# Two-columns-per-step forward substitution for the 32×32 triangular block inverses in `gdn_blocks`

A Trainium2 kernel in Tile, reviewed for correctness before it was run.

## The reference

~~~python
import jax, jax.numpy as jnp
from jax import lax
import numpy as np
D_MODEL = 1024
BATCH = 1
SEQ = 1024
DEPTH = 1
D_MIX = D_MODEL
SB_HEAD_DIM = 64
SB_WIDTH = D_MIX // 2
SB_HEADS = SB_WIDTH // SB_HEAD_DIM
GDN_HEAD_DIM = 128
GDN_WIDTH = D_MIX - SB_WIDTH
GDN_HEADS = GDN_WIDTH // GDN_HEAD_DIM
CONV_WIDTH = 4
CHUNK = 64
BLOCK_Q = 128
EPS = 1e-6
IN_SPLITS = (SB_WIDTH, SB_WIDTH, SB_WIDTH, SB_WIDTH,
             GDN_WIDTH, GDN_WIDTH, GDN_WIDTH, GDN_WIDTH,
             GDN_HEADS, GDN_HEADS)
D_IN = sum(IN_SPLITS)
kernel_name = "hybrid_stickbreak_gated_deltanet_block"
def rmsnorm(x, w):
    x32 = x.astype(jnp.float32)
    y = x32 * lax.rsqrt(jnp.mean(x32 * x32, axis=-1, keepdims=True) + EPS)
    return (y * w.astype(jnp.float32)).astype(x.dtype)
def l2norm(x):
    x32 = x.astype(jnp.float32)
    return x32 * lax.rsqrt(jnp.sum(x32 * x32, axis=-1, keepdims=True) + EPS)
def causal_depthwise_conv(x, w):
    k_taps, t_len = w.shape[0], x.shape[1]
    xp = jnp.pad(x, ((0, 0), (k_taps - 1, 0), (0, 0)))
    out = xp[:, 0:t_len] * w[0]
    for i in range(1, k_taps):
        out = out + xp[:, i:i + t_len] * w[i]
    return out
def stick_breaking_attention(q, k, v):
    t_len, d = q.shape[2], q.shape[3]
    scale = float(1.0 / np.sqrt(d))
    outs = []
    for blk in range(t_len // BLOCK_Q):
        start, end = blk * BLOCK_Q, (blk + 1) * BLOCK_Q
        qb = q[:, :, start:end]
        kb, vb = k[:, :, :end], v[:, :, :end]
        z = jnp.einsum('bhqd,bhkd->bhqk', qb, kb).astype(jnp.float32) * scale
        t_idx = start + jnp.arange(BLOCK_Q)
        s_idx = jnp.arange(end)
        causal = s_idx[None, :] < t_idx[:, None]
        sp = jnp.where(causal, jax.nn.softplus(z), 0.0)
        tail = lax.cumsum(sp, axis=sp.ndim - 1, reverse=True) - sp
        attn = jnp.where(causal, jnp.exp(jax.nn.log_sigmoid(z) - tail), 0.0)
        outs.append(jnp.einsum('bhqk,bhkd->bhqd', attn.astype(v.dtype), vb))
    return jnp.concatenate(outs, axis=2)
def gated_delta_chunked(q, k, v, g, beta):
    out_dtype = v.dtype
    b, h, t_len, dk = q.shape
    dv = v.shape[-1]
    n_chunks = t_len // CHUNK
    q = q.astype(jnp.float32) * float(dk ** -0.5)
    k = k.astype(jnp.float32)
    v = v.astype(jnp.float32)
    resh = lambda a: a.reshape((b, h, n_chunks, CHUNK) + a.shape[3:])
    q, k, v, g, beta = resh(q), resh(k), resh(v), resh(g.astype(jnp.float32)), resh(beta.astype(jnp.float32))
    g = lax.cumsum(g, axis=g.ndim - 1)
    incl = jnp.tril(jnp.ones((CHUNK, CHUNK), dtype=bool))
    strict = jnp.tril(jnp.ones((CHUNK, CHUNK), dtype=bool), k=-1)
    decay = jnp.exp(jnp.where(incl, g[..., :, None] - g[..., None, :], -jnp.inf))
    k_beta = k * beta[..., None]
    v_beta = v * beta[..., None]
    a_mat = jnp.where(strict, jnp.einsum('bhnid,bhnjd->bhnij', k_beta, k) * decay, 0.0)
    eye = jnp.eye(CHUNK, dtype=jnp.float32)
    rhs = jnp.concatenate([v_beta, k_beta * jnp.exp(g)[..., None]], axis=-1)
    sol = lax.linalg.triangular_solve(a_mat + eye, rhs, left_side=True, lower=True,
                                      unit_diagonal=True)
    u, w = sol[..., :dv], sol[..., dv:]
    attn_intra = jnp.where(incl, jnp.einsum('bhnid,bhnjd->bhnij', q, k) * decay, 0.0)
    def step(state, inp):
        q_c, k_c, u_c, w_c, g_c, a_c = inp
        v_new = u_c - jnp.einsum('bhcd,bhde->bhce', w_c, state)
        o_c = jnp.einsum('bhcd,bhde->bhce', q_c * jnp.exp(g_c)[..., None], state) \
            + jnp.einsum('bhij,bhje->bhie', a_c, v_new)
        g_last = g_c[..., -1]
        state = state * jnp.exp(g_last)[..., None, None] + jnp.einsum(
            'bhcd,bhce->bhde', k_c * jnp.exp(g_last[..., None] - g_c)[..., None], v_new)
        return state, o_c
    mv = lambda a: jnp.moveaxis(a, 2, 0)
    state0 = jnp.zeros((b, h, dk, dv), dtype=jnp.float32)
    _, o = lax.scan(step, state0, (mv(q), mv(k), mv(u), mv(w), mv(g), mv(attn_intra)))
    o = jnp.moveaxis(o, 0, 2).reshape(b, h, t_len, dv)
    return o.astype(out_dtype)
def setup_inputs(seed: int = 0) -> dict:
    key = jax.random.key(seed)
    ks = jax.random.split(key, 10)
    f32 = jnp.float32
    x = jax.random.normal(ks[0], (BATCH, SEQ, D_MODEL), f32)
    norm1_w = 1.0 + 0.02 * jax.random.normal(ks[1], (DEPTH, D_MODEL), f32)
    w_in = jax.random.normal(ks[2], (DEPTH, D_MODEL, D_IN), f32) * D_MODEL ** -0.5
    sb_norm_w = 1.0 + 0.02 * jax.random.normal(ks[3], (DEPTH, SB_HEAD_DIM), f32)
    gdn_conv_w = jax.random.normal(ks[4], (DEPTH, CONV_WIDTH, 3 * GDN_WIDTH), f32) * CONV_WIDTH ** -0.5
    gdn_A_log = jnp.log(jax.random.uniform(ks[5], (DEPTH, GDN_HEADS), f32, 1.0, 16.0))
    dt = jnp.exp(jax.random.uniform(ks[6], (DEPTH, GDN_HEADS), f32, float(np.log(1e-3)), float(np.log(1e-1))))
    gdn_dt_bias = dt + jnp.log(-jnp.expm1(-dt))
    gdn_norm_w = 1.0 + 0.02 * jax.random.normal(ks[7], (DEPTH, GDN_HEAD_DIM), f32)
    w_out = jax.random.normal(ks[8], (DEPTH, D_MIX, D_MODEL), f32) * D_MIX ** -0.5
    final_norm_w = 1.0 + 0.02 * jax.random.normal(ks[9], (D_MODEL,), f32)
    return {"x": x, "norm1_w": norm1_w, "w_in": w_in, "sb_norm_w": sb_norm_w,
            "gdn_conv_w": gdn_conv_w, "gdn_A_log": gdn_A_log, "gdn_dt_bias": gdn_dt_bias,
            "gdn_norm_w": gdn_norm_w, "w_out": w_out, "final_norm_w": final_norm_w}
def reference(x, norm1_w, w_in, sb_norm_w, gdn_conv_w, gdn_A_log, gdn_dt_bias,
              gdn_norm_w, w_out, final_norm_w):
    b, t_len, _ = x.shape
    split_idx = [int(s) for s in np.cumsum(IN_SPLITS)[:-1]]
    to_heads = lambda a, n, d: a.reshape(b, t_len, n, d).transpose(0, 2, 1, 3)
    for layer in range(DEPTH):
        h = rmsnorm(x, norm1_w[layer])
        proj = jnp.einsum('btd,de->bte', h, w_in[layer])
        sb_q, sb_k, sb_v, sb_z, g_q, g_k, g_v, g_z, g_b, g_a = jnp.split(proj, split_idx, axis=-1)
        o_sb = stick_breaking_attention(to_heads(sb_q, SB_HEADS, SB_HEAD_DIM),
                                        to_heads(sb_k, SB_HEADS, SB_HEAD_DIM),
                                        to_heads(sb_v, SB_HEADS, SB_HEAD_DIM))
        o_sb = rmsnorm(o_sb.transpose(0, 2, 1, 3), sb_norm_w[layer]).reshape(b, t_len, SB_WIDTH)
        o_sb = o_sb * jax.nn.silu(sb_z)
        qkv = jax.nn.silu(causal_depthwise_conv(jnp.concatenate([g_q, g_k, g_v], axis=-1),
                                                gdn_conv_w[layer]))
        gq, gk, gv = jnp.split(qkv, 3, axis=-1)
        gq = l2norm(to_heads(gq, GDN_HEADS, GDN_HEAD_DIM)).astype(x.dtype)
        gk = l2norm(to_heads(gk, GDN_HEADS, GDN_HEAD_DIM)).astype(x.dtype)
        gv = to_heads(gv, GDN_HEADS, GDN_HEAD_DIM)
        beta = jax.nn.sigmoid(g_b.astype(jnp.float32)).transpose(0, 2, 1)
        decay = (-jnp.exp(gdn_A_log[layer].astype(jnp.float32))
                 * jax.nn.softplus(g_a.astype(jnp.float32) + gdn_dt_bias[layer].astype(jnp.float32)))
        decay = decay.transpose(0, 2, 1)
        o_gdn = gated_delta_chunked(gq, gk, gv, decay, beta)
        o_gdn = rmsnorm(o_gdn.transpose(0, 2, 1, 3), gdn_norm_w[layer]).reshape(b, t_len, GDN_WIDTH)
        o_gdn = o_gdn * jax.nn.silu(g_z)
        mixed = jnp.concatenate([o_sb, o_gdn], axis=-1)
        x = x + jnp.einsum('bte,ed->btd', mixed, w_out[layer])
    return rmsnorm(x, final_norm_w)
_drawn_inputs = setup_inputs
def setup_inputs(seed=0):
    import zlib
    import numpy as np
    out = dict(_drawn_inputs(seed))
    spreads = {}
    factors = {'norm1_w': 3.154, 'sb_norm_w': 6.45, 'gdn_norm_w': 7.69, 'final_norm_w': 2.846}
    for name, (base, spread) in spreads.items():
        noise = np.random.default_rng([zlib.crc32(name.encode()), seed]).standard_normal(out[name].shape)
        drawn = base * np.exp(spread * noise) if base else spread * noise
        out[name] = __import__('jax').numpy.asarray(drawn.astype(out[name].dtype))
    for name, factor in factors.items():
        out[name] = (out[name] * factor).astype(out[name].dtype)
    return out
~~~

## The kernel before

This version passed the check below.

Parts that the change does not touch are left out, as marked.

~~~python
import heapq
from contextlib import ExitStack
import numpy as np
import concourse.bass as bass
import concourse.tile as tile
from concourse import mybir
from concourse.masks import make_identity
F32 = mybir.dt.float32
F32R = mybir.dt.float32r
I32 = mybir.dt.int32
AF = mybir.ActivationFunctionType
ALU = mybir.AluOpType
AX = mybir.AxisListType
P = 128
T = 1024
D = 1024
NB = T // P
NK = D // P
SBH = 8
SBD = 64
GH = 4
EPS = 1e-6
ORDER = "v0 k0 v1 G0 k1 G1 k2 G2 G3 k3 z0 z1 z2 z3 z4 z5 z6 z7".split()
WINDOWS = 6
OUT_WEIGHTS, DELTA, WEIGHTS, BANK, WINDOW, OUTPUT, RESULT, DECAYS = -1, 0, 2, 5, 10, 12, 20, 25
SAME = 130
HOPS = {"A": 145, "G": 75, "P": 197, "V": 130, "S": 900}
TO_PE = 70
PORT = 60
def _rsqrt(V, pool, y, a, n, tag):
    u = pool.tile([P, n], F32, tag=tag, name=tag) if pool else tag
    V.tensor_scalar(y.bitcast(I32), a.bitcast(I32), -0.5, float(0x5F3759DF), ALU.mult, ALU.add)
    for _ in range(3):
        V.scalar_tensor_tensor(u, y, -0.5, y, ALU.mult, ALU.mult)
        V.tensor_tensor(u, u, a, ALU.mult)
        r = V.scalar_tensor_tensor(y, u, 1.5, y, ALU.add, ALU.mult)
    return r
def _rsqrt1(V, y, a, h, u):
    V.tensor_scalar(y.bitcast(I32), a.bitcast(I32), -0.5, float(0x5F3759DF), ALU.mult, ALU.add)
    V.tensor_scalar(h, a, -0.5, None, ALU.mult)
    for _ in range(3):
        V.scalar_tensor_tensor(u, y, h, y, ALU.mult, ALU.mult)
        V.scalar_tensor_tensor(y, u, 1.5, y, ALU.add, ALU.mult)
class Op:
    def __init__(self, eng, ins, cost, prio, seq, table):
# ... lines 46 to 48 left out
class Region:
# ... lines 50 to 56 left out
    def ids(self, ap):
# ... lines 58 to 69 left out
        for s, n in dims:
            first = np.add.outer(first, s * np.arange(n)).ravel()
        return first if self.space == "SB" else first // 16
    def idle(self, now):
        return all(o.end is not None and o.end <= now for o in self.ops)
class Pool:
# ... lines 76 to 78 left out
    def tile(self, shape, dtype, name, tag=None, bufs=1, turn=False):
        if tag is None:
            t = self.pool.tile(shape, dtype, name=name)
        else:
            t = self.pool.tile(shape, dtype, tag=tag, bufs=bufs, name=name)
# ... lines 84 to 340 left out
def block(tc, xT_d, x_d, n1_d, wE_d, wQ_d, wC_d, conv_d, alog_d, dtb_d, mixw_d, wo_d, fnw_d, out_d):
    nc = tc.nc
    ck = Model({"V": nc.vector, "A": nc.scalar, "G": nc.gpsimd, "P": nc.tensor, "S": nc.sync})
    V, A, G, TE, S = ck.V, ck.A, ck.G, ck.P, ck.S
    with ExitStack() as top:
        top.enter_context(tc.manual_schedule(engines={mybir.EngineType.PE}))
        def open_pool(name, space="SB", ctx=top, before=(), **kw):
            if space != "SB":
                kw["space"] = getattr(bass.MemoryType, space)
            return Pool(ck, ctx.enter_context(tc.tile_pool(name=name, bufs=1, **kw)), space, before)
# ... lines 351 to 353 left out
        def pst(tag, bufs):
            return ps.tile([P, 512], F32, tag=tag, bufs=bufs, name=tag)
# ... lines 356 to 359 left out
        step = cst.tile([P, 512], F32, name="step")
        ident = step[:, 384:512]
        n1 = cst.tile([P, NK], F32, name="n1")
        conv = cst.tile([P, 12, 4], F32, name="conv")
        mixw = cst.tile([P, NK], F32, name="mixw")
        alog = cst.tile([P, GH], F32, name="alog")
        dtb = cst.tile([P, GH], F32, name="dtb")
        rstd = cst.tile([P, NB], F32, name="rstd")
        rs8 = cst.tile([P, NB], F32, name="rs8")
        ns8 = cst.tile([P, NB], F32, name="ns8")
        rbc = cst.tile([P, T], F32, name="rbc")
        make_identity(nc, ident)
        sel = cst.tile([P, P], F32, name="sel")
        V.memset(sel, 0.0)
        V.tensor_reduce(sel[:, 0:2], ident.rearrange("p (h d) -> p h d", h=2), AX.X, ALU.add)
        sst, rst, ust = [cst.tile([P, 16], F32, name=n) for n in ("sst", "rst", "ust")]
        V.memset(step[:, 0:384], 0.0)
        rsg = cst.tile([P, GH, NB], F32, name="rsg")
        ssg = cst.tile([P, GH, NB], F32, name="ssg")
        rkq = cst.tile([P, GH, 2, NB], F32, name="rkq")
        gsc = {n: cst.tile([P, GH, NB], F32, name=n) for n in ("beta", "cum", "eg", "neg", "egl", "kd")}
        qk_s = dr.tile([8, 2, P, T], F32R, name="qk_s")
        v_s = dr.tile([NB, P, SBH, 2, SBD], F32R, name="v_s")
        gate_s = dr.tile([NK, P, T], F32, name="gate_s")
        o_s = dr.tile([4, P, T], F32, name="o_s")
        ss_s = dr.tile([4, 4, 2, 256], F32, name="ss_s")
        rs_s = dr.tile([4, 4, 2, 256], F32, name="rs_s")
        og_s = dr.tile([NB, P, GH, P], F32, name="og_s")
        cum_s = dr.tile([2, GH, NB, P], F32, name="cum_s")
        dt_s = dr.tile([GH, 2, P, 4, P], F32, name="dt_s")
        xd0 = dr.tile([32, 32], F32, name="xd0")
# ... lines 391 to 394 left out
        xh = px.tile([P, NK, T], F32R, name="xh")
        xl = px.tile([P, NK, T], F32R, name="xl")
        s0_ctx = top.enter_context(ExitStack())
        s0 = open_pool("s0", ctx=s0_ctx)
        class Columns:
            def __init__(self, e):
                self.e, self.raw, self.hl = e, [], []
            def load(self):
                ck.prio, prio = WEIGHTS, ck.prio
                for u in range(2):
                    r = pr.tile([P, 512], F32, tag="wer", bufs=2, name="wer")
# ... lines 406 to 408 left out
            def split(self):
                ck.prio, prio = WEIGHTS, ck.prio
                r = self.raw[len(self.hl)]
                h = pr.tile([P, 4, P], F32R, tag="weh", bufs=3, name="weh")
                l = pr.tile([P, 4, P], F32R, tag="wel", bufs=3, name="wel")
# ... lines 414 to 422 left out
        def q_evac(pt, i, half):
            t = s0.tile([P, 2, 512], F32, tag="xr", bufs=8, name="xq")
# ... lines 425 to 429 left out
        for tag, bufs in (("kh", 1), ("kl", 1), ("q2", 1), ("v2a", 2), ("v2a", 2), ("cc", 2), ("cc", 2), ("sg7", 1)):
            chl.append(at_.tile([P, 2, 520], F32R, tag=tag, bufs=bufs, name="chl"))
        sm = at_.tile([P, 768], F32, tag="sg5", name="sm")
# ... lines 433 to 439 left out
        for k in range(NK):
            w = s0.tile([P, 512], F32, tag="wcr", bufs=6, name="wq")
            wh = s0.tile([P, 512], F32R, tag="wqh", bufs=2, name="wqh")
            wl = s0.tile([P, 512], F32R, tag="wql", bufs=2, name="wql")
            xr = s0.tile([P, T], F32, tag="xr", bufs=8, name="xr")
# ... lines 445 to 461 left out
        for b in range(NB):
            xr = s0.tile([P, T], F32, tag="xr", bufs=8, name="xr")
            S.dma_start(xr, x_d[b * P:(b + 1) * P, :])
            A.activation(xr, xr, AF.Square, accum_out=ssx[:, b:b + 1])
            wc = s0.tile([P, 520], F32, tag="wcr", bufs=6, name="wcr")
# ... lines 467 to 470 left out
        S.dma_start(mixw, mixw_d)
        V.tensor_scalar(ssx, ssx, 1.0 / D, EPS, ALU.mult, ALU.add)
        _rsqrt(V, None, rstd, ssx, NB, ux)
        V.tensor_scalar(rs8, rstd, 0.125, None, ALU.mult)
# ... lines 475 to 481 left out
        def v_evac(pt, b, col, h0):
            src = pt[:, col:col + 256].rearrange("p (h d) -> p h d", d=SBD)
            v2 = at_.tile([P, 4, 2, SBD], F32R, tag=("al", "ah")[b % 2], bufs=2, name="v2e")
# ... lines 485 to 489 left out
        def diagonal(dgp, g):
            dg = dgp[:, g % 2].rearrange("p (b t) -> p b t", b=2)
            V.tensor_tensor(dg, ident.unsqueeze(1).to_broadcast([P, 2, P]),
                            rstd[:, 2 * g:2 * g + 2].unsqueeze(2).to_broadcast([P, 2, P]), ALU.mult)
            return dg
        def row_scale(half, dgs):
# ... lines 496 to 503 left out
        xinv = [gd.tile([P, 4, P], F32, name=f"xinv{i}") for i in range(2)]
        w64 = gd.tile([64, 4, 64], F32, name="w64")
        edge = gd.tile([P, 3], F32, name="edge")
# ... lines 507 to 511 left out
        def values(part):
            cs = slice(264 * part, 264 + 256 * part)
            n = 264 - 8 * part
            for b in range(NB):
                if part == 0 and 4 < b < 7:
                    row_scale(b - 5, dgs)
                if part == 0 and 4 <= b < 6:
                    dgp = at_.tile([P, 2, 256], F32, tag="sg3", name="dg")
# ... lines 520 to 535 left out
        def decays(me):
            n32 = GH * NB
            V.tensor_tensor(xg, ga[:, :, 4:8].rearrange("p c h -> p h c"), dtb.unsqueeze(2).to_broadcast([P, GH, NB]), ALU.add)
            V.scalar_tensor_tensor(ab, xg, -1.0, xg, ALU.mult, ALU.max)
            A.activation(ug, ab, AF.Exp, scale=-1.0)
            A.activation(ea, alog, AF.Exp)
            V.tensor_scalar(y1, ug, 2.0, None, ALU.add)
            V.reciprocal(y1, y1)
            V.tensor_tensor(y1, y1, ug, ALU.mult)
            V.tensor_tensor(y2, y1, y1, ALU.mult)
            V.tensor_scalar(hn, y2, 1.0 / 17.0, 1.0 / 15.0, ALU.mult, ALU.add)
            for c in (13.0, 11.0, 9.0, 7.0, 5.0, 3.0, 1.0):
                V.tensor_tensor(hn, hn, y2, ALU.mult)
                V.tensor_scalar(hn, hn, 1.0 / c, None, ALU.add)
            V.tensor_tensor(hn, hn, y1, ALU.mult)
            V.tensor_scalar(xg, xg, 0.0, None, ALU.max)
            V.scalar_tensor_tensor(hn, hn, 2.0, xg, ALU.mult, ALU.add)
            r = V.scalar_tensor_tensor(hn, hn, -1.0, ea.unsqueeze(2).to_broadcast([P, GH, NB]), ALU.mult, ALU.mult)
            hf = hn.rearrange("p h c -> p (h c)")
            yield r
# ... lines 556 to 571 left out
            cs = at_.tile([P, 2 * P], F32, tag="al", bufs=2, name="cs")
# ... lines 573 to 576 left out
            for h in range(GH):
                for g in range(2):
                    hc = slice(4 * g, 4 * g + 4)
                    dt = gd.tile([P, 4, P], F32, tag=("at", "nkv")[g], bufs=3, turn=True, name="dt")
                    S.dma_start(dt, cum_s[0, h, hc].partition_broadcast(P))
                    G.tensor_tensor(dt, dt, cum[:, h, hc].unsqueeze(2).to_broadcast([P, 4, P]), ALU.subtract)
                    G.affine_select(dt, dt, pattern=[[0, 4], [1, P]], compare_op=ALU.is_ge, fill=-1e4, base=0, channel_multiplier=-1)
                    A.activation(dt, dt, AF.Exp)
# ... lines 585 to 589 left out
        def k_evac(i):
            def evac(pt, half):
                hs = slice(half * 512, (half + 1) * 512)
                lo = pr.tile([P, 512], F32R, tag="kt", bufs=2, name="kt")
                kt = lo.bitcast(F32)
                first(V.tensor_tensor, kt, pt, rbc[:, hs], ALU.mult)
                hi = pr.tile([P, 512], F32R, tag="sqh", bufs=1, name="sqh")
# ... lines 597 to 602 left out
        def z_evac(i):
            n = (i + 4) % NK
            def evac(pt, half):
                hs = slice(half * 512, (half + 1) * 512)
                zt = pr.tile([P, 512], F32, tag="kt", bufs=2, name="zt")
                first(V.tensor_tensor, zt, pt, rbc[:, hs], ALU.mult)
                zs = pr.tile([P, 512], F32, tag="sqh", bufs=1, name="zs")
# ... lines 610 to 616 left out
        def g_evac(h, kind):
            if kind == 1:
                gst[h] = dict(kq=[])
            if kind == 2:
                gst[h]["vt"] = gd.tile([P, NB, P], F32, tag="vt", name="vt")
            wv = conv[:, 4 * kind + h, :]
            def evac(pt, half):
                pre = gd.tile([P, 515], F32, tag="pre", bufs=2, name="pre")
# ... lines 625 to 633 left out
                for i in range(1, 4):
                    first(V.scalar_tensor_tensor, ac if i == 3 else pt, pre[:, i:i + 512], wv[:, i:i + 1], pt, ALU.mult, ALU.add)
                if kind == 1:
                    gst[h]["kq"].append(gd.tile([P, 4, 2, P], F32, tag="kq", bufs=5, name="kq"))
# ... lines 638 to 693 left out
                        h, l = cols.hl[k // 4]
                        mm3(pt, h[:, k % 4, :], l[:, k % 4, :], xh[:, k, hs], xl[:, k, hs], k == 0, k == NK - 1)
                        if k < NK - 1:
                            yield
                    if half == 0:
                        if name[0] == "G":
                            ev = g_evac(int(name[1]), int(name[2]))
                        else:
                            ev = {"k": k_evac, "z": z_evac}[name[0]](int(name[1]))
                    if half and name[0] == "G" and name[1] > "1":
                        yield lambda: f"c{2 * int(name[1]) - 4}" in flags
                    flags[name if half else name + ".0"] = ev(pt, half)
                    yield
                if nxt is None:
                    nxt = take()
                    if nxt is None and todo:
                        yield lambda: any(ok() for _, ok in todo)
                        nxt = take()
                    split(nxt, 2)
            flags["proj"] = True
        def until(name):
            yield lambda: name in flags
            yield flags[name]
        def delta_pre():
            yield lambda: "v0" in flags
            yield from decays(pre)
            for h in range(GH):
                yield from until(f"G{h}0")
                yield lambda: h < 2 or f"c{2 * h - 3}" in flags
                yield from gdn_norms(h)
                for g in range(2):
                    u = 2 * h + g
                    yield from until(f"G{h}2" if g else f"G{h}2.0")
                    yield lambda: (u < 2 or f"i{u - 2}" in flags) and (u < 3 or f"c{u - 3}" in flags)
                    yield from gdn_pre(h, g)
        def delta_blocks():
            for h in range(GH):
                yield lambda: h == 0 or f"i{2 * h - 1}" in flags
                yield from gdn_blocks(h)
                flags[f"b{h}"] = True
        def delta_solve():
            for h in range(GH):
                for g in range(2):
                    yield lambda: f"b{h}" in flags
                    yield from gdn_inv(h, g)
                    flags[f"i{2 * h + g}"] = True
        def delta_scan():
            for h in range(GH):
                for g in range(2):
                    u = 2 * h + g
                    yield lambda: f"i{u}" in flags
                    yield from until(f"q{u}")
                    yield from gdn_chain(h, g)
                    flags[f"c{u}"] = True
            rq = rkq[:, :, 1]
            t0 = gd.tile([P, GH, NB], F32, tag="yt", name="t0")
            V.tensor_tensor(t0, rq, rq, ALU.mult)
            V.scalar_tensor_tensor(ssg, ssg, 1.0 / (P * P), t0, ALU.mult, ALU.mult)
            V.tensor_scalar(ssg, ssg, EPS, None, ALU.add)
            fl = lambda t: t.rearrange("p h c -> p (h c)")
            _rsqrt(V, gd, fl(t0), fl(ssg), GH * NB, "tm")
            V.scalar_tensor_tensor(rsg, rq, P ** -0.5, t0, ALU.mult, ALU.mult)
            flags["g"] = True
        def gdn_norms(h):
            ss = gd.tile([P, 2, NB], F32, tag="ss", name="ss")
            kns = []
            for g in range(2):
                kq = gst[h]["kq"][g]
                kns.append(gd.tile([P, 4, P], F32, tag="kn", bufs=4, turn=True, name="kn"))
                for which in range(2):
                    tp = pz()
                    for j in range(4):
                        TE.transpose(tp[:, j * P:(j + 1) * P], kq[:, j, which, :], ident)
                    if which == 0:
                        A.activation(kns[g].rearrange("p c d -> p (c d)"), tp, AF.Copy)
                    for j in range(4):
                        js = tp[:, j * P:(j + 1) * P]
                        A.activation(js, js, AF.Square, accum_out=ss[:, which, 4 * g + j:4 * g + j + 1])
                    yield
            V.tensor_scalar(ss, ss, EPS, None, ALU.add)
            rr = rkq[:, h]
            _rsqrt(V, gd, rr.rearrange("p a c -> p (a c)"), ss.rearrange("p a c -> p (a c)"), 2 * NB, "rru")
            r2b = gd.tile([P, NB], F32, tag="r2b", bufs=2, turn=True, name="r2b")
            V.tensor_tensor(r2b, rr[:, 0, :], rr[:, 0, :], ALU.mult)
            V.tensor_tensor(r2b, r2b, gsc["beta"][:, h], ALU.mult)
            mr2b = gd.tile([P, NB], F32, tag="mr2b", name="mr2b")
            r = V.tensor_scalar(mr2b, r2b, -1.0, None, ALU.mult)
            nk = gd.tile([P, NB], F32, tag="nk", name="nk")
            V.tensor_tensor(nk, ss[:, 0, :], rr[:, 0, :], ALU.mult)
            r2k = gd.tile([P, NB], F32, tag="r2k", bufs=2, turn=True, name="r2k")
            V.tensor_tensor(r2k, r2b, gsc["kd"][:, h], ALU.mult)
            for g in range(2):
                cs = slice(4 * g, 4 * g + 4)
                gst[h, g] = dict(kn=kns[g], r2b=r2b[:, cs], mr2b=mr2b[:, cs], nk=nk[:, cs], r2k=r2k[:, cs])
            yield r
        def gdn_pre(h, g):
            st = gst[h, g]
            kq, vt = gst[h]["kq"][g], gst[h]["vt"]
            kn, nk, mr2b = st["kn"], st["nk"], st["mr2b"]
            cs = slice(4 * g, 4 * g + 4)
            dt = gd.tile([P, 4, P], F32, tag="dt", bufs=2, name="dt")
            S.dma_start(dt, dt_s[h, g])
            nkv = gd.tile([P, 4, P], F32, tag="nkv", bufs=3, turn=True, name="nkv")
            S.dma_start(nkv, cum_s[1, h, cs].partition_broadcast(P))
            nm = dt
            at = gd.tile([P, 4, P], F32, tag="at", bufs=3, turn=True, name="at")
            for i in range(2):
                gpt = pz()
                for j in range(2):
                    c = 2 * i + j
                    TE.matmul(gpt[:, j * 256:(j + 1) * 256], kq[:, c, 0, :], kq[:, c, :, :].rearrange("p a t -> p (a t)"),
                              start=True, stop=True)
                gv = gpt.rearrange("p (j a t) -> p j a t", j=2, a=2)
                V.tensor_tensor(at[:, 2 * i:2 * i + 2, :], gv[:, :, 1, :], dt[:, 2 * i:2 * i + 2, :], ALU.mult)
                for j in range(2):
                    c = 2 * i + j
                    r = V.scalar_tensor_tensor(nm[:, c, :], gpt[:, j * 256:j * 256 + P], mr2b[:, c:c + 1], dt[:, c, :], ALU.mult, ALU.mult)
                yield
            st.update(nkv=nkv, nm=nm, at=at)
            flags[f"p{2 * h + g}"] = r
            qg = kq[:, :, 1, :]
            r = G.tensor_tensor(qg, qg, nkv, ALU.mult)
            yield
            tp = pz()
            for j in range(4):
                TE.transpose(tp[:, j * P:(j + 1) * P], vt[:, 4 * g + j, :], ident)
            for j in range(4):
                A.activation(nkv[:, j, :], tp[:, j * P:(j + 1) * P], AF.Copy, scale=nk[:, j:j + 1])
            flags[f"q{2 * h + g}"] = r
            yield
        def gdn_blocks(h):
            bd = dr.tile([32, 32, 32], F32, tag="bd", bufs=2, name="bd")
            xd = dr.tile([32, 1024], F32, tag="xd", bufs=2, name="xd")
            xs = gd.tile([P, 8, 32], F32, tag="xs", name="xs")
            S.dma_start(xs.rearrange("p r i -> p (r i)"),
                        xd0.rearrange("(g r) i -> g (r i)", g=4).unsqueeze(0).to_broadcast([32, 4, 256]))
            for g in range(2):
                yield from until(f"p{2 * h + g}")
                nm = gst[h, g]["nm"]
                for b in range(4):
                    bs = slice(32 * b, 32 * b + 32)
                    S.dma_start(bd.rearrange("(c b) k i -> c b k i", b=4)[4 * g:4 * g + 4, b].rearrange("c k i -> k c i"), nm[bs, :, bs])
            br = gd.tile([P, 32, 32], F32, tag="br", name="br")
            bf = br.rearrange("p k i -> p (k i)")
            S.dma_start(bf[:, 0:992], bd.rearrange("n k i -> n (k i)")[:, 0:992].unsqueeze(1).to_broadcast([32, 4, 992]))
            V.memset(bf[:, 33:1024:33], 1.0)
            for i in range(1, 32):
                tm = gd.tile([P, 8, 32], F32, tag="tm", name="tm")
                V.tensor_tensor(tm[:, :, 0:i + 1], xs[:, :, 0:i + 1],
                                br[:, 0:i + 1, i].unsqueeze(1).to_broadcast([P, 8, i + 1]), ALU.mult)
                V.tensor_reduce(xs[:, :, i], tm[:, :, 0:i + 1], AX.X, ALU.add)
            S.dma_start(xd.rearrange("n (q f) -> (n q) f", q=4), xs.rearrange("p r i -> p (r i)"))
            xc = gd.tile([P, 8, 32], F32, tag="xc", name="xc")
            S.dma_start(xc, xd.rearrange("(c b) (r i) -> (b r) c i", b=4, i=32))
            wc = gd.tile([P, 8, 32], F32, tag="wc", name="wc")
            r = V.transpose(wc.rearrange("p c i -> p (c i)"), xc.rearrange("p c i -> p (c i)"))
            gst[h]["xc"], gst[h]["wc"] = xc, wc
            yield r
        def gdn_inv(h, g):
            st = gst[h, g]
            nm = st["nm"]
            X, W = xinv[g], w64
            quads = [slice(32 * q, 32 * q + 32) for q in range(4)]
            yield lambda: busy["inv"] == 0 and (h == 0 or f"c{2 * h + g - 2}" in flags)
            busy["inv"] = 1
            xc, wc = [gst[h][n][:, 4 * g:4 * g + 4] for n in ("xc", "wc")]
            A.activation(W[0:32, :, 0:32], wc[0:32], AF.Copy)
            A.activation(W[32:64, :, 32:64], wc[32:64], AF.Copy)
            for q in range(4):
                A.activation(X[quads[q], :, quads[q]], xc[quads[q]], AF.Copy)
            y1p = pz()
            yv = y1p[:, 0:P].rearrange("p (c i) -> p c i", c=4)
            for q in range(2):
                o = 64 * q
                for c in range(4):
                    TE.matmul(yv[o + 32:o + 64, c, :], nm[o:o + 32, c, o + 32:o + 64], wc[o:o + 32, c, :], start=True, stop=True)
            y1 = gd.tile([P, 4, 32], F32, tag="yt", name="y1")
            for q in range(2):
                o = 64 * q
                r = V.tensor_copy(y1[o + 32:o + 64], yv[o + 32:o + 64])
            yield r
            x1p = pz()
            xv = x1p[:, 0:P].rearrange("p (c i) -> p c i", c=4)
            for q in range(2):
                o = 64 * q
                for c in range(4):
                    TE.matmul(xv[o:o + 32, c, :], y1[o + 32:o + 64, c, :], xc[o + 32:o + 64, c, :], start=True, stop=True)
            for c in range(4):
                TE.matmul(xv[32:64, c, :], xc[32:64, c, :], y1[32:64, c, :], start=True, stop=True)
            r = V.tensor_copy(W[32:64, :, 0:32], xv[32:64])
            for q in range(2):
                o = 64 * q
                A.activation(X[o:o + 32, :, o + 32:o + 64], xv[o:o + 32], AF.Copy)
            yield r
            y2p = pz()
            yv2 = y2p[:, 0:256].rearrange("p (c i) -> p c i", c=4)
            for c in range(4):
                TE.matmul(yv2[64:128, c, :], nm[0:64, c, 64:128], W[:, c, :], start=True, stop=True)
            y2 = gd.tile([P, 4, 64], F32, tag="yt", name="y2")
            yield A.activation(y2[64:128], yv2[64:128], AF.Copy)
            x2p = pz()
            xv2 = x2p[:, 0:256].rearrange("p (c i) -> p c i", c=4)
            for c in range(4):
                TE.matmul(xv2[0:64, c, :], y2[64:128, c, :], X[64:128, c, 64:128], start=True, stop=True)
            r = V.tensor_copy(X[0:64, :, 64:128], xv2[0:64])
            busy["inv"] = 0
            yield r
        def gdn_chain(h, g):
            st = gst[h, g]
            kq, kn, nkv, at = gst[h]["kq"][g], st["kn"], st["nkv"], st["at"]
            r2b, r2k = st["r2b"], st["r2k"]
            X = xinv[g]
            s_prev = gst[h].get("state")
            pend = []
            for j in range(4):
                c = 4 * g + j
                bank = pc()
                ks, tx = [bank[:, n * P:(n + 1) * P] for n in range(2)]
                if c == 0:
                    xc = nkv[:, 0, :]
                else:
                    TE.matmul(ks, kq[:, j, 0, :], s_prev, start=True, stop=True)
                    xc = gd.tile([P, P], F32, tag="xct", name="xct")
                    yield V.scalar_tensor_tensor(xc, ks, gsc["neg"][:, h, c:c + 1], nkv[:, j, :], ALU.mult, ALU.add)
                TE.matmul(tx, X[:, j, :], xc, start=True, stop=True)
                vr = gd.tile([P, P], F32, tag="vr", bufs=2, name="vr")
                r = None
                if c < NB - 1:
                    v2 = gd.tile([P, P], F32, tag="v2", bufs=2, name="v2")
                    r = V.tensor_scalar(v2, tx, r2k[:, j:j + 1], None, ALU.mult)
                t_vr = A.activation(vr, tx, AF.Copy, scale=r2b[:, j:j + 1])
                yield r
                if c < NB - 1:
                    ds = pz()[:, 0:P]
                    TE.matmul(ds, kn[:, j, :], v2, start=True, stop=True)
                    s_new = gd.tile([P, P], F32, tag="state", bufs=3, name="state")
                    if c == 0:
                        t_s = V.tensor_copy(s_new, ds)
                    else:
                        t_s = V.scalar_tensor_tensor(s_new, s_prev, gsc["egl"][:, h, c:c + 1], ds, ALU.mult, ALU.add)
                    yield None if pend else t_s
                if pend:
                    yield pend.pop()()
                def out(c=c, j=j, s_in=s_prev, vr=vr):
                    ob = pz()[:, 0:P]
                    if c > 0:
                        TE.matmul(ob, kq[:, j, 1, :], s_in, start=True, stop=False)
                    TE.matmul(ob, at[:, j, :], vr, start=(c == 0), stop=True)
                    oe = gd.tile([P, P], F32, tag="goe", name="goe")
                    A.activation(oe, ob, AF.Copy)
                    S.dma_start(og_s[c, :, h, :], oe)
                    A.activation(ob, ob, AF.Square, accum_out=ssg[:, h, c:c + 1])
                    return t_s
                pend.append(out)
                if c < NB - 1:
                    s_prev = s_new
            yield t_vr
            yield pend.pop()()
            gst[h]["state"] = s_prev
        hd = {}
        ccs = []
        def attention():
            yield lambda: "sp" in flags
            for i in range(2):
                ccs.append(at_.tile([P, T + 1], F32, tag="cc", bufs=2, name="cc"))
                V.memset(ccs[i][:, T:T + 1], 0.0)
            for h in range(SBH):
                yield lambda: f"k{h // 2}" in flags
                kh = at_.tile([P, T], F32R, tag="kh", name="kh")
                kl = at_.tile([P, T], F32R, tag="kl", name="kl")
                q2 = at_.tile([P, T], F32R, tag="q2", name="q2")
                v2 = at_.tile([P, NB, P], F32R, tag="v2a", bufs=2, name="v2a")
                i, r = h // 2, slice((h % 2) * 64, (h % 2) * 64 + 64)
                loads = []
                twice = lambda a: a[r, :].unsqueeze(1).to_broadcast([SBD, 2, T])
                for t, src in ((q2, qk_s[i, :, r, :].rearrange("n d t -> d n t")), (kh, twice(qk_s[4 + i, 0])), (kl, twice(qk_s[4 + i, 1]))):
                    loads.append(S.dma_start(t.bitcast(F32), src.bitcast(F32)))
                S.dma_start(v2.bitcast(F32), v_s[:, :, h].rearrange("b s u d -> s b (u d)").bitcast(F32))
                hd[h] = (q2, kh, kl, v2)
                yield loads
                for b in range(NB):
                    tok = f"w{b}"
                    yield lambda: busy[tok] == 0 and len([1 for v in busy if v[0] == "w" and busy[v]]) < WINDOWS
                    busy[tok] = 1
                    yield Stream(window(h, b), 10 + 0.01 * (8 * h + b), WINDOW + 0.01 * (8 * h + b))
                    if b % 2:
                        yield Stream(pair(h, b // 2), 10 + 0.01 * (8 * h + b - 1), WINDOW + 0.01 * (8 * h + b - 1))
                    yield lambda: f"s{h}{b}" in flags
            yield lambda: f"e{SBH - 1}{NB // 2 - 1}" in flags
        sgs = {}
        def window(h, b):
            q2, kh, kl, v2 = hd[h]
            end = (b + 1) * P
            sg = at_.tile([P, end], F32, tag=f"sg{b}", name="sg")
            cc = ccs[b % 2][:, T - end:T + 1]
            cuts = (0, 384, end) if end == 640 else (*range(0, end, 512), end)
            for s0, s1 in list(zip(cuts, cuts[1:]))[::-1]:
# ... lines 991 to 995 left out
                A.activation(z[:, 0:n], z[:, 0:n], AF.Sigmoid, scale=ns8[:, b:b + 1])
                own = step[:, 512 - n:512][:, ::-1] if s1 == end else step[:, 0:1].to_broadcast([P, n])
                V.tensor_tensor_scan(cc[:, s0:s1][:, ::-1], z[:, 0:n][:, ::-1], own,
                                     0.0 if s1 == end else cc[:, s1:s1 + 1], ALU.mult, ALU.max)
# ... lines 1000 to 1004 left out
        def pair(h, p):
# ... lines 1006 to 1017 left out
            for j in range(p + 2):
                if j <= p:
# ... lines 1020 to 1026 left out
                    ah = at_.tile([P, 512], F32R, tag="ah", bufs=2, name="ah")
                    al = at_.tile([P, 512], F32R, tag="al", bufs=2, name="al")
# ... lines 1029 to 1038 left out
                if j == 1:
# ... lines 1040 to 1042 left out
                    oe = at_.tile([P, 2 * P], F32, tag="oe", bufs=2, turn=True, name="oe")
# ... lines 1044 to 1056 left out
            A.activation(oe[r], ov[x], AF.Copy)
            yield V.tensor_tensor(oe[r], ov[r], oe[r], ALU.add)
            busy["po"] = 0
            flags[f"e{h}{p}"] = S.dma_start(o_s[h // 2, r, ts], oe[r])
            if h % 2:
# ... lines 1062 to 1064 left out
                TE.matmul(sp, sel, oe, start=True, stop=True)
                V.tensor_scalar(oe[0:2], sp[0:2], 1.0 / SBD, EPS, ALU.mult, ALU.add)
                flags[f"t{h // 2}{p}"] = S.dma_start(ss_s[h // 2, p], oe[0:2])
                yield
# ... lines 1069 to 1082 left out
        def wo_raw(k):
            pool, tag, bufs = {4: (pools[0], "wor", 1), 5: (pools[0], "xr", 1), 6: (pools[0], "mh", 1), 7: (pools[0], "ml", 1),
                               0: (at_, "v2a", 2), 1: (at_, "kh", 1), 2: (at_, "sg7", 1), 3: (at_, "v2a", 2)}[k]
            r = pool.tile([P, D], F32, tag=tag, bufs=bufs, name="wor")
            wts[k] = r
            return S.dma_start(r, wo_d[k * P:(k + 1) * P, :])
        def wo_split(k):
            w, pool = wts[k], pools[k < 4]
            wh, wl = [pool.tile([P, D], F32R, name=f"wo{n}{k}") for n in "hl"]
            A.activation(wh, w, AF.Copy, scale=mixw[:, k:k + 1])
            wts[k] = (wh, wl, V.scalar_tensor_tensor(wl, w, mixw[:, k:k + 1], wh.bitcast(F32), ALU.mult, ALU.subtract))
        def out_weights():
# ... lines 1095 to 1114 left out
            fnw = wts["fnw"] = pools[1].tile([P, D], F32, name="fnw")
# ... lines 1116 to 1118 left out
        def mixed_delta():
            for b in range(NB):
                yield lambda: "wo" in flags and "z3" in flags and (b < 2 or "fnw" in flags and (b < 3 or f"m{b - 3}" in flags))
                fi = pools[0]
                mx = fi.tile([P, 512], F32, **(dict(tag="wor") if b % 3 == 2 else dict(tag="mx", bufs=2, turn=True)), name="mx")
                gt = pools[b % 3 // 2].tile([P, 4, P], F32, tag="gt", bufs=2 - b % 3 // 2, turn=True, name="gt")
# ... lines 1125 to 1133 left out
        def prepare():
            for b, g in halves():
                bs = slice(b * P, (b + 1) * P)
                if g:
# ... lines 1138 to 1141 left out
                    xr = pool.tile([P, D], F32, **(dict(tag="cc", bufs=2) if b % 2 else dict(tag="xr")), name="xr")
                    S.dma_start(xr, x_d[bs, :])
                    mh = pool.tile([P, NK, P], F32R, tag=("mh", "kl")[b % 2], name="mh")
                    ml = pool.tile([P, NK, P], F32R, tag=("ml", "q2")[b % 2], name="ml")
# ... lines 1146 to 1149 left out
                else:
                    yield lambda: all(f"c{j}{b}." in flags for j in range(4)) and "z6" in flags
                    oa, rb, ga = [pools[0].tile([P, n, P], F32, tag=t, bufs=2, turn=True, name=t) for t, n in (("oa", 4), ("rb", 4), ("ga", 3))]
                    S.dma_start(oa, o_s[:, :, bs].rearrange("j r t -> r j t"))
                    for u in range(2):
                        S.dma_start(rb[64 * u:64 * u + 64], rs_s[:, b // 2, u, (b % 2) * P:(b % 2) * P + P].unsqueeze(0).to_broadcast([SBD, 4, P]))
                    S.dma_start(ga, gate_s[0:3, :, bs].rearrange("k e t -> e k t"))
                    r = G.tensor_tensor(rb[:, 0:3, :], rb[:, 0:3, :], ga, ALU.mult)
# ... lines 1158 to 1161 left out
                fv = pools[0].tile([P, 512], F32, tag="mf", bufs=2, name="mf")
# ... lines 1163 to 1170 left out
        def product():
            ys = {}
            for b, half in halves():
# ... lines 1174 to 1183 left out
                if not half:
                    yield lambda: "fnw" in flags
                    y = pools[1].tile([P, D], F32, tag="y", bufs=2, name="y")
                    sy = pools[1].tile([P, 3], F32, tag="sy", bufs=2, name="sy")
                for n, k in [(n, k) for n in range(len(parts)) for k in ks]:
# ... lines 1189 to 1198 left out
                    if k == 3:
                        V.tensor_tensor(y[:, hs], pt, xr[:, hs], ALU.add)
                        if last:
                            A.activation(xr[:, hs], y[:, hs], AF.Square, scale=D ** -0.5, accum_out=sy[:, n:n + 1])
                            G.tensor_tensor(y[:, hs], y[:, hs], wts["fnw"][:, hs], ALU.mult)
                            if n == 1:
                                V.scalar_tensor_tensor(sy[:, 0:1], sy[:, 0:1], EPS, sy[:, 1:2], ALU.add, ALU.add)
                    yield
                if half:
                    continue
                ry = pools[1].tile([P, 1], F32, tag="ry", bufs=2, name="ry")
                os_ = slice(b * P, (b + 1) * P)
                if last:
                    V.tensor_tensor(sy[:, 0:1], sy[:, 0:1], sy[:, 2:3], ALU.add)
                    _rsqrt1(V, ry, sy[:, 0:1], sy[:, 1:2], sy[:, 2:3])
                    A.activation(y[:, 0:512], y[:, 0:512], AF.Copy, scale=ry[:, 0:1])
# ... lines 1215 to 1217 left out
                else:
                    A.activation(xr, y, AF.Square, scale=D ** -0.5, accum_out=sy[:, 0:1])
                    V.tensor_scalar(sy[:, 0:1], sy[:, 0:1], EPS, None, ALU.add)
                    _rsqrt1(V, ry, sy[:, 0:1], sy[:, 1:2], sy[:, 2:3])
                    V.scalar_tensor_tensor(y, y, ry[:, 0:1], wts["fnw"], ALU.mult, ALU.mult)
# ... lines 1223 to 1231 left out
        for ops in ck.order.values():
            for a, b in zip(ops, ops[1:]):
                tc.add_manual_dep(b.ins, a.ins.name, order, reason="order")
def kernel(x, norm1_w, w_in, sb_norm_w, gdn_conv_w, gdn_A_log, gdn_dt_bias, gdn_norm_w, w_out, final_norm_w):
# ... lines 1236 to 1240 left out
    args = [nc.dram_tensor(n, a.shape, mybir.dt.from_np(a.dtype), kind="ExternalInput").ap() for n, a in arrays.items()]
    args.append(nc.dram_tensor("out", (T, D), F32, kind="ExternalOutput").ap())
# ... lines 1243 to 1262 left out
~~~

## The change

The serial inversion of the 32×32 unit-triangular blocks is cut from 31 steps to 16 by solving an even column and the odd column after it together. The link between the two is removed beforehand: each odd column of `br` gains the preceding even column times the coupling entry on the superdiagonal, for all rows at once. With zeros on the even diagonal during the fold and ones afterwards, each pair needs one broadcast multiply and one reduction. This should shorten the VectorE chain on the delta-rule path.

~~~diff
--- before.py
+++ after.py
@@ -835,14 +835,22 @@
                     S.dma_start(bd.rearrange("(c b) k i -> c b k i", b=4)[4 * g:4 * g + 4, b].rearrange("c k i -> k c i"), nm[bs, :, bs])
             br = gd.tile([P, 32, 32], F32, tag="br", name="br")
             bf = br.rearrange("p k i -> p (k i)")
             S.dma_start(bf[:, 0:992], bd.rearrange("n k i -> n (k i)")[:, 0:992].unsqueeze(1).to_broadcast([32, 4, 992]))
-            V.memset(bf[:, 33:1024:33], 1.0)
-            for i in range(1, 32):
-                tm = gd.tile([P, 8, 32], F32, tag="tm", name="tm")
-                V.tensor_tensor(tm[:, :, 0:i + 1], xs[:, :, 0:i + 1],
-                                br[:, 0:i + 1, i].unsqueeze(1).to_broadcast([P, 8, i + 1]), ALU.mult)
-                V.tensor_reduce(xs[:, :, i], tm[:, :, 0:i + 1], AX.X, ALU.add)
+            V.memset(bf[:, 66:1024:66], 0.0)
+            V.memset(bf[:, 33:1024:66], 1.0)
+            tm = gd.tile([P, 512], F32, tag="tm", name="tm")
+            fold = tm[:, 0:450].rearrange("p (k m) -> p k m", m=15)
+            V.tensor_tensor(fold, br[:, 0:30, 2:32:2], bf[:, 67:1024:66].unsqueeze(1).to_broadcast([P, 30, 15]), ALU.mult)
+            V.tensor_tensor(br[:, 0:30, 3:32:2], br[:, 0:30, 3:32:2], fold, ALU.add)
+            V.memset(bf[:, 0:1024:66], 1.0)
+            for i in range(0, 32, 2):
+                n = i + 2
+                tm = gd.tile([P, 512], F32, tag="tm", name="tm")
+                tv = tm[:, 0:16 * n].rearrange("p (r u k) -> p r u k", r=8, u=2)
+                V.tensor_tensor(tv, xs[:, :, 0:n].unsqueeze(2).to_broadcast([P, 8, 2, n]),
+                                br[:, 0:n, i:i + 2].rearrange("p k u -> p u k").unsqueeze(1).to_broadcast([P, 8, 2, n]), ALU.mult)
+                V.tensor_reduce(xs[:, :, i:i + 2], tv, AX.X, ALU.add)
             S.dma_start(xd.rearrange("n (q f) -> (n q) f", q=4), xs.rearrange("p r i -> p (r i)"))
             xc = gd.tile([P, 8, 32], F32, tag="xc", name="xc")
             S.dma_start(xc, xd.rearrange("(c b) (r i) -> (b r) c i", b=4, i=32))
             wc = gd.tile([P, 8, 32], F32, tag="wc", name="wc")
~~~

## The check

The check is the build for the chip, then a run in the instruction-level simulator with its race detector on. The run must end, and the outputs must be finite and agree with the reference within bounds. The ways it can end:

A. it passes
B. a data race: two accesses to the same memory (SBUF, PSUM or DRAM) that nothing orders, a PSUM bank conflict among them
C. a semaphore race: a wait that different increments can meet, or an increment or clear that is not ordered with a wait and can change what the wait sees
D. deadlock or hang: instructions wait on each other for ever, whether the build finds the cycle, the simulator stops, or the run times out
E. NaN or inf turns up in an output or on the way
F. wrong values: finite, but they differ from the reference by more than the check allows
G. a read of memory that was never written or still holds another tile's data, or an access out of bounds
H. the build refuses the kernel: no space, an operand or instruction that the hardware rules do not allow, or a check of the builder such as low-precision accumulation
I. the chip stops the program with an error

## The review, before the run

**Algebra.** With strictly upper N, the old loop computes X[r,i] = I[r,i] + Σ_{k<i} X[r,k]·N[k,i]. For a pair (i, i+1), the odd column needs N[k,i+1] + N[k,i]·N[i,i+1] for k<i, and plain N[i,i+1] at k=i. The fold implements this. `bf[:, 67:1024:66]` is (2,3), (4,5), …, (30,31), which is 15 entries. `br[:, 0:30, 2:32:2]` is 30×15, and 450 values fit the 512-wide `tm`.

**Diagonals.** `66:1024:66` zeroes (2,2) to (30,30), so the k=i row gains nothing in the fold. `33:1024:66` sets (1,1), (3,3), …, (31,31). `0:1024:66` then sets (0,0), (2,2), …, (30,30). Offset 991, which is (30,31), is the last value the DMA loads, so the coupling operands are all present.

**Lower triangle.** The old step read only k≤i. The paired step reads k=0…i+1 for both columns, so it also reads (i+1, i), just below the diagonal. That entry multiplies the identity value still held in `xs[:, :, i+1]` and must be exactly zero. For loaded rows it is, because `affine_select` fills -1e4 there, Exp gives 0, and `nm` is a product with that `dt`.

**Row 31, the least trusted place.** The unchanged load is `S.dma_start(bf[:, 0:992], ...)`, which covers rows 0 to 30. Row 31 occupies offsets 992 to 1023. The old loop needed only (31,31), offset 1023, which its memset supplied.

The last new trip has i=30 and n=32, and reads `br[:, 0:32, 30:32]`. At k=31, u=0 this is (31,30), offset 31·32+30 = 1022.

The possible writers of offset 1022 are:
- the DMA, which stops at 991;
- the zero memset, which stops at 990;
- the odd-one memset, which hits 957 and 1023;
- the even-one memset, which stops at 990;
- the fold, which writes rows 0 to 29 only.

Nothing shown writes it. `bd` does hold the zero in DRAM, but that row is never fetched.

A zero in `xs` does not mask the value, since 0·NaN is NaN. All eight rows of `xs[:, :, 30]` are poisoned on every partition. They flow through `xd`, `xc`, `wc` and `xinv` into the scan and the output.

**NaN or stale tile.** If the `br` slot lies on bytes that a tile of pool `s0` wrote, the read may be refused instead. Visible `s0` tags total about 53 KB: `xr` 8×4096, `wcr` 6×2080, `wqh` and `wql` 4096 each. Before `br`, `gd` has already requested `xinv`, `at`, `nkv`, `kq`, `pre`, `vt`, `kn`, `dt` and `xs`, nearly 60 KB. If slots follow request order and `gd` starts where `s0` did, `br` lies beyond the old bytes and the value is the NaN fill. The layout lines are not shown, so this is an estimate.

**Ordering.** The memsets, fold, multiplies and reductions all run on VectorE over tracked tiles. The DMA of `bf` precedes the memsets through a write-after-write dependency on `br`. The reduction writes `xs[:, :, i:i+2]` only after the multiply has read it. `tm` has one slot, and each new tile waits for the previous one's last reader. No semaphore is hand-written here, and no PSUM is touched.

**Shapes.** `tv`, the `xs` broadcast and the transposed `br` view are all [P, 8, 2, n], with three free dimensions. The reduction along X yields [P, 8, 2], matching `xs[:, :, i:i+2]`. The in-place add into odd columns uses identical input and output patterns.

**Space.** `tm` grows from 1024 to 2048 bytes per partition. SBUF looks heavily used, so a build refusal is possible but unproven. The later `_rsqrt(..., "tm")` tile is smaller than the slot.

**Numerics.** The fold only reassociates fp32 products. It should not by itself exceed the bounds.

Chances: A 4%, B 1%, C 1%, D 1%, E 51%, F 3%, G 30%, H 8%, I 1%.
Forecast: E.

## The result

The version read memory that it had not written, or went out of bounds.

~~~text
RuntimeError: Attempt to read data for sbuf tensor br_2154 (id: 269) accessed memory that's partially uninitialized
~~~

## The repair

A later version passed the same check. Against the failing version:

~~~diff
--- before.py
+++ after.py
@@ -829,19 +829,19 @@
                         xd0.rearrange("(g r) i -> g (r i)", g=4).unsqueeze(0).to_broadcast([32, 4, 256]))
             for g in range(2):
                 yield from until(f"p{2 * h + g}")
                 nm = gst[h, g]["nm"]
                 for b in range(4):
                     bs = slice(32 * b, 32 * b + 32)
                     S.dma_start(bd.rearrange("(c b) k i -> c b k i", b=4)[4 * g:4 * g + 4, b].rearrange("c k i -> k c i"), nm[bs, :, bs])
             br = gd.tile([P, 32, 32], F32, tag="br", name="br")
             bf = br.rearrange("p k i -> p (k i)")
-            S.dma_start(bf[:, 0:992], bd.rearrange("n k i -> n (k i)")[:, 0:992].unsqueeze(1).to_broadcast([32, 4, 992]))
+            S.dma_start(bf[:, 0:1024], bd.rearrange("n k i -> n (k i)")[:, 0:1024].unsqueeze(1).to_broadcast([32, 4, 1024]))
             V.memset(bf[:, 66:1024:66], 0.0)
             V.memset(bf[:, 33:1024:66], 1.0)
             tm = gd.tile([P, 512], F32, tag="tm", name="tm")
             fold = tm[:, 0:450].rearrange("p (k m) -> p k m", m=15)
             V.tensor_tensor(fold, br[:, 0:30, 2:32:2], bf[:, 67:1024:66].unsqueeze(1).to_broadcast([P, 30, 15]), ALU.mult)
             V.tensor_tensor(br[:, 0:30, 3:32:2], br[:, 0:30, 3:32:2], fold, ALU.add)
             V.memset(bf[:, 0:1024:66], 1.0)
             for i in range(0, 32, 2):
                 n = i + 2
~~~

## Why

**The fault.** The load of `br` was left as it was: `S.dma_start(bf[:, 0:992], ...)`. It fills rows 0 to 30 of each 32×32 block and leaves row 31, offsets 992 to 1023. That suited the old loop. Its last step, i = 31, read `br[:, 0:i + 1, i]`. In row 31 that touches only (31,31), offset 31·32 + 31 = 1023, and the old memset `bf[:, 33:1024:33]` wrote it.

The new loop takes two columns over the same rows: `br[:, 0:n, i:i + 2]` with `n = i + 2`. For the even column this reaches row i + 1, one place below the diagonal. In the trips up to i = 28 that row is at most 29, inside the load. In the trip i = 30, n is 32 and the operand is `br[:, 0:32, 30:32]`. It includes (31,30), offset 31·32 + 30 = 1022.

No writer of `br` reaches 1022:
- the DMA ends at 991;
- `66:1024:66` ends at 990;
- `33:1024:66` hits 957 and then 1023;
- `0:1024:66` ends at 990;
- the fold writes rows 0 to 29 only.

Every other element of that operand is written: (30,30) at 990 by the even ones, (31,31) at 1023 by the odd ones, and rows 0 to 30 by the load. So one fp32 element per partition is missing, which fits "partially uninitialized" on `br_2154`. The fold's own reads are covered: rows 0 to 29, and couplings at 67 to 991. By this count the multiply of the trip i = 30 is the only read of `br` that can raise the message.

**The repair.** One line changes. The load becomes `bf[:, 0:1024]` from the full 1024 elements of each `bd` block, so row 31 arrives with the rest. The source is complete, because the stores into `bd` copy all of `nm[bs, :, bs]`, 32 rows by 32 columns in each of four chunks, for all four values of b and both of g.

The value that arrives is the one the algebra needs. (31,30) lies below the diagonal, where `affine_select` puts -1e4 before `Exp`, so the decay factor and the product in `nm` are zero. The not-yet-solved `xs[:, :, 31]` then adds nothing to column 30. The load also brings the raw diagonal entry (31,31), but the later memset `bf[:, 33:1024:66]` replaces it with 1.0, and the tile's dependencies keep the load before that write.

This cures the fault and does not merely silence the check, since the multiply now receives the true coefficient. The repaired version passed with the zeros, the fold, the ones, the paired loop and the larger `tm` all unchanged, so none of those had to change.

A memset of `bf[:, 1022:1023]` to 0.0 with the short load kept should do the same; not run.

**Not settled.** **Not settled.** The message does not name the head or the instruction; the trip is found by counting.

## On a chip

By the code, it can give wrong values: the multiply would take whatever bytes lie at offset 1022 and multiply them by `xs[:, :, 31]`, so a finite stale value would corrupt the inverse where that column holds a one, a NaN or infinity would spoil column 30 in every row, and a stale zero would be harmless. No chip run is shown, and this rests on the code alone.

## The review in hindsight

The review named the cause exactly but chose another letter. The deciding step was listing every writer of `br` against offset 1022 and concluding "Nothing shown writes it." That is already an unwritten read, and the zero in `bd` that the repair fetches was named too.

The forecast then moved to the consequence: "If slots follow request order and `gd` starts where `s0` did, `br` lies beyond the old bytes and the value is the NaN fill." Two things were assumed there. One was a memory layout that depends on lines left out, which the review itself called an estimate. The other was that the element would pass through the read as NaN rather than be refused there.

The printed code fixes the missing write, so it could not support 51% for E over 30% for G. The earliest event the code does establish is the read of `br` in the trip i = 30, before any product with that element exists. The checks on ordering, shapes and the rest of the diagonals held: the repaired version passed without touching them.

## What to carry to other kernels

When a loop is widened to take several columns or rows per trip, recompute the full set of elements that each operand reads, the last trip included, and compare it with every writer of that buffer. The ends of the range are not enough: here 1023 is written and 1022 is not. A load trimmed to what the old loop needed, such as 992 of 1024 elements, is the first line to recheck. A coefficient that ought to be zero must still be written, even when its partner is zero almost everywhere.
